# A change to a kernel

A Trainium2 kernel in raw Bass. Each change is traced through the code before it is run; then its result is given, and at the end why.

## The inputs

From the reference program:

~~~python
D_MODEL = 2048
BATCH = 1
SEQ = 256
DEPTH = 1
CHUNK = 64
RET_WIDTH = D_MODEL // 2
ATT_WIDTH = D_MODEL - RET_WIDTH
RET_HEADS = 8
ATT_HEADS = 8
RET_HEAD_DIM = RET_WIDTH // RET_HEADS
ATT_HEAD_DIM = ATT_WIDTH // ATT_HEADS
MIX_WIDTH = RET_WIDTH + ATT_WIDTH
IN_WIDTH = 4 * RET_WIDTH + 3 * ATT_WIDTH
LEFT_CHUNKS = 8
BAND = (LEFT_CHUNKS + 1) * CHUNK
REL_CLIP = 128
REL_SIZE = (CHUNK - 1) + REL_CLIP + 1
D_FF = 4 * D_MODEL
ROPE_BASE = 10000.0
EPS = 1e-6
GN_EPS = 1e-5
kernel_name = "hymba_retention_chunkattn_sqrelu_block"
_drawn_inputs = setup_inputs
def setup_inputs(seed: int = 0) -> dict:
    key = jax.random.key(seed)
    ks = jax.random.split(key, 12)
    f32 = jnp.float32
    nrm = lambda k, shape, scale: jax.random.normal(k, shape, f32) * scale
    return {
        "x": jax.random.normal(ks[0], (BATCH, SEQ, D_MODEL), f32),
        "norm1_g": 1.0 + nrm(ks[1], (DEPTH, D_MODEL), 0.05),
        "w_in": nrm(ks[2], (DEPTH, D_MODEL, IN_WIDTH), D_MODEL ** -0.5),
        "ret_norm_g": 1.0 + nrm(ks[3], (DEPTH, RET_WIDTH), 0.05),
        "q_norm_g": 1.0 + nrm(ks[4], (DEPTH, ATT_HEAD_DIM), 0.05),
        "k_norm_g": 1.0 + nrm(ks[5], (DEPTH, ATT_HEAD_DIM), 0.05),
        "rel_bias": nrm(ks[6], (DEPTH, ATT_HEADS, REL_SIZE), 0.2),
        "w_out": nrm(ks[7], (DEPTH, MIX_WIDTH, D_MODEL), MIX_WIDTH ** -0.5),
        "norm2_g": 1.0 + nrm(ks[8], (DEPTH, D_MODEL), 0.05),
        "w_ff1": nrm(ks[9], (DEPTH, D_MODEL, D_FF), D_MODEL ** -0.5),
        "w_ff2": nrm(ks[10], (DEPTH, D_FF, D_MODEL), D_FF ** -0.5),
    }
def setup_inputs(seed=0):
    import zlib
    import numpy as np
    out = dict(_drawn_inputs(seed))
    spreads = {}
    factors = {'ret_norm_g': 2.876, 'q_norm_g': 8.0, 'k_norm_g': 8.0, 'rel_bias': 3.01}
    for name, (base, spread) in spreads.items():
        noise = np.random.default_rng([zlib.crc32(name.encode()), seed]).standard_normal(out[name].shape)
        drawn = base * np.exp(spread * noise) if base else spread * noise
        out[name] = __import__('jax').numpy.asarray(drawn.astype(out[name].dtype))
    for name, factor in factors.items():
        out[name] = (out[name] * factor).astype(out[name].dtype)
    return out
~~~

## The kernel

This version passes the check below. Parts that the changes do not touch are left out, as marked.

~~~python
from contextlib import ExitStack
import numpy as np
import concourse.bass as bass
from concourse import mybir
P = 128
D_MODEL, SEQ, CHUNK = 2048, 256, 64
HEADS, HD = 8, 128
D_FF = 4 * D_MODEL
REL_CLIP = 128
EPS, GN_EPS = 1e-6, 1e-5
ROPE_BASE = 10000.0
MT = SEQ // P
KT = D_MODEL // P
N_ATT, N_RET, N = 3 * HD, 4 * HD, 512
SLAB_KT = 4
SLABS = KT // SLAB_KT
PIECES = 8
PIECE_KT = KT // PIECES
# ... lines 19 to 31 stand in the diff
G_LAST = G_OUT + OUT_GROUPS - 2
RING = 3
RAW = 5
# ... lines 35 to 47 left out
def hybrid_block(nc, x, x_cols, w_att, w_ret, w_out, w_up, w_down, gains, rel_windows, rope_cos, rope_sin, decay, out):
    f32, f32r = mybir.dt.float32, mybir.dt.float32r
    ALU, ACT, AX = mybir.AluOpType, mybir.ActivationFunctionType, mybir.AxisListType
    with ExitStack() as ctx:
        def sb(name, shape, dt=f32):
            return ctx.enter_context(nc.sbuf_tensor(name, shape, dt))
        def sem(name):
            return ctx.enter_context(nc.semaphore(name))
        base = (nc.sbuf_base + 31) // 32 * 32
        arena = sb("arena", [P, 204 * 256])
        def at(name, kb, shape, dt=f32):
            return nc.alloc_sbuf_tensor_at(name, shape, dt, offset=base + int(kb * 1024))
        xs = at("xs", 0, [P, MT, D_MODEL])
# ... lines 61 to 66 left out
        raw = at("raw", 152, [P, RAW, SLAB_KT * N])
        hid = at("hid", 192, [P, MT, N])
# ... lines 69 to 87 left out
        junk = at("junk", 200, [P, N])
# ... lines 89 to 92 left out
        ss = sb("ss", [P, MT, OUT_GROUPS])
# ... lines 94 to 96 left out
        ss2 = sb("ss2", [P, MT, OUT_GROUPS])
        ms2 = sb("ms2", [P, MT])
# ... lines 99 to 104 stand in the diff
        a_qk = at("a_qk", 147, [P, MT, 2 * HD])
        a_qT = at("a_qT", 149, [P, SEQ])
        a_kT = at("a_kT", 150, [P, SEQ])
# ... lines 108 to 114 left out
        a_pT = at("a_pT", 198.5, [P, SCORE_COLS])
        rp = at("r_proj", 51, [P, MT, N_RET])
# ... lines 117 to 126 left out
        r_eg = at("r_eg", 94.5, [P, MT, HD])
        r_sg = at("r_sg", 95.5, [P, MT, HD])
        r_gate = at("r_gate", 96.5, [P, MT, HD])
        r_z = at("r_z", 97.5, [P, MT, HD])
        r_zn = at("r_zn", 98.5, [P, MT, HD])
        xc = [at(f"xc{b}", (200, 48, 52, 56)[b], [P, SLAB_KT * SEQ])[:] for b in range(SLABS)]
        acc = [[ctx.enter_context(nc.psum_tensor(f"acc{p}{m}", [P, N], f32)) for m in range(MT)] for p in range(2)]
        bankA, bankB, bankC, bankD = [ctx.enter_context(nc.psum_tensor(f"bank{b}", [P, N], f32)) for b in "ABCD"]
        bH, bY, bZ, bW = acc[1][0], acc[1][1], acc[0][0], acc[0][1]
        bX, bF, bT = bankC, bankD, [bankA, bankB]
        x_in = [sem(f"x_in{c}") for c in range(OUT_GROUPS)]
        xc_in = [None] * FINE + [sem(f"xc_in{q}") for q in range(FINE, PIECES)]
        half_in = [None] + [sem(f"half_in{s}") for s in range(1, SLABS)]
        x_tile_in = [sem(f"x_tile_in{k}") for k in range(2 * FINE)]
        w_tile_in = [sem(f"w_tile_in{k}") for k in range(2 * FINE - 1)]
# ... lines 142 to 146 left out
        xc_hi = sem("xc_hi")
        xc_lo = sem("xc_lo")
        bias_in = [sem(f"bias_in{i}") for i in range(BLOCKS)]
        slab_in = [sem(f"slab_in{s}") for s in range(SLABS)]
# ... lines 151 to 157 left out
        ident_ok = sem("ident_ok")
        half_ok = sem("half_ok")
# ... lines 160 to 166 stand in the diff
        ms2_ok = sem("ms2_ok")
        me2_ok = sem("me2_ok")
# ... lines 169 to 252 left out
        def piece(buffer, q, first, last):
            start = q % SLOTS * PIECE_KT * N
# ... lines 255 to 260 stand in the diff
            if p < 0:
                return w_out, OUT_GROUPS - 2
            g, c = p // 4, 2 * (p % 2)
            return (w_up, 4 * g + c) if kind(p) == "U" else (w_down, 4 * g + c)
        def sources(p):
            order = [(p - 1, "Z1")]
# ... lines 267 to 288 left out
            return plan
        def slab_no(p, step):
# ... lines 291 to 305 stand in the diff
            return plan, free
# ... lines 307 to 314 stand in the diff
            if p < 0:
                return 1, ("Z1", "Z2", "H1", "H2").index(name)
            first, second = (3, 2) if kind(p) == "D" else (2, 3)
            return {"a": (0, 0), "b": (1, 0), "e": (0, 1), "d": (1, 1), "Z1": (1, first), "Z2": (1, second),
                    "H1": (0, first), "H2": (0, second)}[name]
# ... lines 320 to 339 left out
        def _(sp):
# ... lines 341 to 349 left out
            def load_in(i, name):
                r, _, after = IN_PLAN[i, name]
                if after >= 0:
                    sp.wait_ge(lo_done, 2 * after + 2)
                if name[0] in "IJ":
                    row, table, n = ((2 * i + (name[0] == "J")) * SLABS + int(name[1])) * P, w_att, N_ATT
                else:
                    c, k = {"a": (0, 0), "b": (1, 0), "e": (0, 1), "d": (1, 1), "Z1": (1, 2), "Z2": (1, 3),
                            "H1": (0, 2), "H2": (0, 3)}[name]
                    row, table, n = ((2 * i + c) * SLABS + k) * P, w_ret, N_RET
                sp.dma_start(raw[:, r, 0:SLAB_KT * n], table[row:row + P, :]).then_inc(in_raw[r], 16)
            def load_decay(u):
                if u >= 2:
                    sp.wait_ge(r_sT_ok, u - 1)
                sp.dma_start(dec[:, u % 2, :], decay[:, RET_ORDER[u], :]).then_inc(decay_in[u % 2], 16)
            def load_bias(i):
                pair = slice(2 * i, 2 * i + 2)
                sp.dma_start(bias[:, pair, :], rel_windows[:, pair, :]).then_inc(bias_in[i], 16)
            half_x, half_w = PIECE_KT * SEQ, PIECE_KT * N_ATT
            x_pieces = x_cols.rearrange("p k t -> p (k t)")
            for k in range(2 * FINE):
                sp.dma_start(xc[0][:, k * SEQ:(k + 1) * SEQ],
                             x_pieces[:, k * SEQ:(k + 1) * SEQ]).then_inc(x_tile_in[k], 16)
                if k >= 2:
# ... lines 374 to 406 stand in the diff
                    elif name == "J1":
                        load_decay(2 * i)
                    elif name == "Z1":
                        load_decay(2 * i + 1)
            load_group(G_OUT, w_out, 0, N)
            sp.wait_ge(piece_used, in_first(BLOCKS - 1, "P3") + 2)
            for c in range(OUT_GROUPS):
                sp.dma_start(xs[:, :, c * N:(c + 1) * N], x_rows[:, :, c * N:(c + 1) * N]).then_inc(x_in[c], 16)
            for c in range(1, OUT_GROUPS - 1):
                load_group(G_OUT + c, w_out, c, N)
            for p in range(PAIRS + 1):
                for owner, name in sources(p):
# ... lines 419 to 421 left out
                    if pieces:
                        sp.wait_ge(lo_done, 8 * G_LAST + pieces)
                    elif after >= 0:
                        sp.wait_ge(slab_lo, after + 1)
                    row = ((first + c) * SLABS + k) * P
# ... lines 427 to 439 left out
        def _(pool):
# ... lines 441 to 454 left out
            def add_ret(i, into, c, k, done, count):
                row = ((2 * i + c) * SLABS + k) * P
# ... lines 457 to 487 left out
        def _(pe):
# ... lines 489 to 528 left out
            def att_scores(h):
# ... lines 530 to 532 left out
                nc.tensor.matmul(bankA[:, P:P + SEQ], a_qT[:, P:SEQ], a_kT[:, 0:SEQ],
                                 start=True, stop=True).then_inc(a_scores, 1)
            def att_PT(h):
                pe.wait_ge(a_p_ok, h + 1)
                for b in range(3):
                    mm = nc.tensor.transpose(bankB[:, b * P:(b + 1) * P], a_p[:, b * P:(b + 1) * P], ident[:])
# ... lines 539 to 546 stand in the diff
                first, second = ret_banks(u)
                for m in range(MT):
                    nc.tensor.transpose(first[:, tile_cols(m)], r_qk[:, m, 0:HD], ident[:])
                for m in range(MT):
                    mm = nc.tensor.transpose(second[:, tile_cols(m)], r_qk[:, m, HD:2 * HD], ident[:])
# ... lines 552 to 610 left out
            def tile_piece(q):
                for t in (2 * q, 2 * q + 1):
                    o = t % 2
                    cols = piece(w_hi, q, o * N_ATT, (o + 1) * N_ATT)
# ... lines 615 to 619 left out
                    pe.wait_ge(xc_lo, t + 1)
# ... lines 621 to 629 left out
            def in_piece(q):
                if q < FINE:
                    tile_piece(q)
                    return
                i, step, half = in_step(q)
# ... lines 635 to 642 stand in the diff
                    for t in tiles:
                        fresh = step in ("I0", "J0", "Q1", "P5") and t == 0
                        wide = N if fresh else n
# ... lines 646 to 653 stand in the diff
                        nc.tensor.matmul(bank[:, 0:n], stationary(step, m, t)[1], piece(w_hi, q, start, start + n),
                                         start=False, stop=False, skip_group_check=True)
                pe.wait_ge(lo_done, q + 1)
                for bank, m in banks:
                    for t in tiles:
                        start = (t - 2 * half) * n
# ... lines 660 to 666 left out
            for w in range(WARM_UP):
                bank = (bankD, bZ, bW)[max(0, w - WARM_UP + 3)]
                nc.tensor.matmul(bank[:, N_ATT:N], ident[:], ident[:], start=True, stop=True)
            work = {}
# ... lines 671 to 677 stand in the diff
                at_piece(i, 36, ret_scores, 2 * i)
                at_piece(i, 37, ret_y, 2 * i)
                at_piece(i + 1, 1, ret_ZT, 2 * i)
                late = i == BLOCKS - 1
# ... lines 682 to 707 left out
            def product(p, step, form, bank, first=False):
# ... lines 709 to 716 left out
                for t in range(SLAB_KT):
                    cols = slice(t * N, (t + 1) * N)
# ... lines 719 to 723 left out
                for t in range(SLAB_KT):
                    cols = slice(t * N, (t + 1) * N)
# ... lines 726 to 728 left out
            def last_slab(p, step):
                form = REST + (0 if place(p, step)[1] == 2 else MT)
                s, half = slab_no(p, step), N // 2
                pe.wait_ge(slab_lo, s + 1)
                wh, wl = w_hi[:, ring(s)], w_lo[:, ring(s)]
                for m, bank, first, end in ((0, bH, 0, N), (1, bY, 0, half), (1, bX, half, N)):
                    for t in range(SLAB_KT):
                        cols = slice(t * N + first, t * N + end)
# ... lines 737 to 850 left out
        def _(act):
            def hi_piece(g, q, n):
                if q % 2 == 0:
                    act.wait_ge(slab_in[q // 2], 16 * (g - G_OUT) + 32)
                act.wait_ge(piece_used, 8 * g + q + 1 - SLOTS)
                nc.scalar.activation(piece(w_hi, q, 0, PIECE_KT * n),
                                     raw[:, q // 2, (q % 2) * PIECE_KT * n:(q % 2 + 1) * PIECE_KT * n],
                                     ACT.Copy).then_inc(hi_done, 1)
# ... lines 859 to 865 stand in the diff
                elif half == 0 and step == "P6":
                    act.wait_ge(in_summed, 2 * i + 2)
                elif half == 0 and step == "P7":
                    act.wait_ge(in_b, 16 * i + 16)
                elif half == 0 and step == "P4":
# ... lines 871 to 876 left out
                nc.scalar.activation(piece(w_hi, q, 0, n), raw[:, r, half * n:(half + 1) * n], ACT.Copy).then_inc(hi_done, 1)
# ... lines 878 to 885 left out
            def evacuate(closing, last, banks, dst, n):
                act.wait_ge(rstd1_ok, 1)
                for m in range(MT):
                    if m == 0:
                        act.wait_ge(m0_done, closing)
                    else:
                        act.wait_ge(piece_used, last + 1)
                    nc.scalar.activation(dst[:, m, :], banks[m][:, 0:n], ACT.Copy,
# ... lines 894 to 906 stand in the diff
                act.wait_ge(a_T, h + 1)
                nc.scalar.activation(a_qT[:], bankA[:, 0:SEQ], ACT.Copy, scale=gq[:, 0:1]).then_inc(a_qT_ok, 1)
                nc.scalar.activation(a_kT[:], bankB[:, 0:SEQ], ACT.Copy,
                                     scale=gv[:, GV_K:GV_K + 1]).then_inc(a_kT_ok, 1)
            def att_exp(h):
# ... lines 912 to 915 left out
            def att_pT(h):
                act.wait_ge(a_PT, h + 1)
                nc.scalar.activation(a_pT[:], bankB[:, 0:SCORE_COLS], ACT.Copy).then_inc(a_pT_ok, 1)
            def att_mix(h):
                act.wait_ge(a_pv, h + 1)
                nc.scalar.activation(zT_hi[:, HEADS + h, :], bankA[:, 0:SEQ], ACT.Copy).then_inc(a_mix_hi, 1)
            def ret_proj(u):
# ... lines 923 to 933 left out
            def ret_scale(u):
                act.wait_ge(r_z_ok, u + 1)
                act.wait_ge(r_rs_ok, u + 1)
                for m in range(MT):
                    ins = nc.scalar.activation(r_zn[:, m, :], r_z[:, m, :], ACT.Copy, scale=r_rs[:, m:m + 1])
                ins.then_inc(r_zn_ok, 1)
            def ret_mix(u):
                h = RET_ORDER[u]
                act.wait_ge(r_ZT, u + 1)
                nc.scalar.activation(zT_hi[:, h, :], ret_banks(u)[0][:, 0:SEQ], ACT.Copy,
                                     scale=gv[:, GV_RET + h:GV_RET + h + 1]).then_inc(r_mix_hi, 1)
            def keep_in_q1(i):
                act.wait_ge(piece_used, in_first(i, "Q1") + 2)
# ... lines 947 to 949 left out
            def keep_in_p5(i):
                act.wait_ge(piece_used, in_first(i, "P5") + 2)
# ... lines 952 to 954 left out
            def set_y(i):
                act.wait_ge(w_set, i + 1)
                act.wait_ge(acc_read_act, 8 * i + 4)
                nc.scalar.activation(bY[:], bX[:], ACT.Copy).then_inc(y_set, 1)
            def set_h(i):
                act.wait_ge(q1_kept, i + 1)
                act.wait_ge(acc_read_act, 8 * i + 3)
                nc.scalar.activation(bH[:], in_q1[:], ACT.Copy).then_inc(h_set, 1)
            def s_hi(f):
                act.wait_ge(ms_ok, 1)
                act.wait_ge(s_mix_ok, f + 1)
                nc.scalar.activation(sf_hi[:, f, :], s_mix[:, f, :], ACT.Copy).then_inc(sf_hi_ok, 1)
            def x_hi(e):
                if e >= FINE:
                    act.wait_ge(xc_in[e], 16)
                for k in range(2 * e, 2 * e + 2):
                    x_tile_hi(k)
            def x_tile_hi(k):
                nc.scalar.activation(hT_hi[:, k, :], xc[k // SLAB_KT][:, (k % SLAB_KT) * SEQ:(k % SLAB_KT + 1) * SEQ],
                                     ACT.Copy, scale=gv[:, GV_NORM1 + k:GV_NORM1 + k + 1]).then_inc(xc_hi, 1)
            nc.scalar.dma_start(gv[:], gains).then_inc(gains_in, 16)
            for t in range(2):
                nc.scalar.dma_start(raw[:, 0, t * N_ATT:(t + 1) * N_ATT],
                                    w_att[0:P, t * N_ATT:(t + 1) * N_ATT]).then_inc(w_tile_in[t], 16)
# ... lines 979 to 981 left out
            for t in range(2 * FINE):
                act.wait_ge(x_tile_in[t], 16)
                x_tile_hi(t)
                if t == 2 * FINE - 1:
                    act.wait_ge(slab_in[0], 16)
                else:
                    act.wait_ge(w_tile_in[t], 16)
                nc.scalar.activation(piece(w_hi, t // 2, t % 2 * N_ATT, (t % 2 + 1) * N_ATT),
                                     raw[:, 0, t * N_ATT:(t + 1) * N_ATT],
                                     ACT.Copy).then_inc(hi_done if t % 2 else tile_hi, 1)
            def squares(m, c, sums, before, spare=junk[:]):
                if before:
# ... lines 994 to 1037 stand in the diff
                at_piece(i + 1, 0, ret_scale, u)
                at_piece(i + 1, 1, ret_mix, u)
                at_piece(i + 1, 0 if late else 2, ret_exp, u + 1)
                at_piece(i + 1, 1 if late else 3, ret_qT, u + 1)
                at_piece(i + 1, 4 if late else 6, ret_scale, u + 1)
# ... lines 1043 to 1050 stand in the diff
                    hi_piece(G_OUT, nxt - 8 * G_OUT, N)
                if q == PIECES:
# ... lines 1053 to 1055 left out
            group(G_OUT, N, N, {j: work.get(8 * G_OUT + j, []) for j in range(PIECES)})
# ... lines 1057 to 1099 left out
                    act.wait_ge(x_stage, 2 * c + m + 1)
                    x_hi_of(REST + 2 * (c - 2) + m, sx[:, 3 + m if c == 2 else m, :])
# ... lines 1102 to 1108 stand in the diff
                                       6: [lambda: hi_slab(0)], 7: [lambda: hi_slab(1)]})
            def relu(u, n):
                if n % 2 == 0:
                    act.wait_ge(half_used, 2 * u + 2 + n // 2)
                else:
                    act.wait_ge(slab_used, slab_no(u, "H2" if n >= 2 else "Z2") + 1)
                if up_block(u, n) >= 2:
                    act.wait_ge(hid_tr, up_block(u, n) - 1)
                nc.scalar.activation(hid[:, n % 2, :], (bZ, bW, bH, bY)[n][:], ACT.Relu,
                                     scale=rstd2[:, n % 2:n % 2 + 1]).then_inc(relu_ok, 1)
            def square(u, n):
                act.wait_ge(relu_ok, up_block(u, n) + 1)
                nc.scalar.activation(hid[:, n % 2, :], hid[:, n % 2, :], ACT.Square).then_inc(hid_ok, 1)
            def keep_q1(p):
                act.wait_ge(slab_used, slab_no(p, "Q1") + 1)
# ... lines 1124 to 1230 left out
        def _(dve):
# ... lines 1232 to 1238 left out
            def in_sum(i, other, read):
# ... lines 1240 to 1243 left out
            def set_z(i):
# ... lines 1245 to 1248 left out
            def set_w(i):
# ... lines 1250 to 1270 left out
            def s_second():
# ... lines 1272 to 1274 left out
            def s_third():
# ... lines 1276 to 1291 left out
            def att_mean_squares(h):
                dve.wait_ge(a_ss_ok, h + 1)
                nc.vector.tensor_scalar(a_ms[:], a_ss[:], EPS, None, ALU.add).then_inc(a_ms_ok, 1)
            def att_norm(h):
                dve.wait_ge(a_rs_ok, h + 1)
# ... lines 1297 to 1303 stand in the diff
                dve.wait_ge(mask_ok, h // 2 + 1)
                dve.wait_ge(a_scores, h + 1)
                hb = bias[:, h, :]
                nc.vector.tensor_tensor(a_s[:, 0:P], bankA[:, 0:P], hb[:, P:2 * P], ALU.add)
                nc.vector.tensor_tensor(a_s[:, P:P + SEQ], bankA[:, P:P + SEQ], hb, ALU.add).then_inc(a_s_ok, 1)
                dve.wait_ge(a_s_ok, h + 1)
                nc.vector.tensor_reduce(a_mx[:, 0:1], a_s[:, 0:P], AX.X, ALU.max)
                nc.vector.tensor_reduce(a_mx[:, 1:2], a_s[:, P:P + SEQ], AX.X, ALU.max).then_inc(a_mx_ok, 1)
                dve.wait_ge(a_mx_ok, h + 1)
                nc.vector.tensor_scalar(a_nmx[:], a_mx[:], -1.0, None, ALU.mult).then_inc(a_nmx_ok, 1)
            def att_probs(h):
# ... lines 1315 to 1318 left out
                nc.vector.tensor_scalar(a_p[:, P:P + SEQ], a_e[:, P:P + SEQ], a_rc[:, 1:2], None,
                                        ALU.mult).then_inc(a_p_ok, 1)
            def att_mix(h):
# ... lines 1322 to 1324 left out
            def ret_rotate(u):
                dve.wait_ge(rope_in, 2 * 16)
                dve.wait_ge(acc_read_act, 8 * (u // 2) + 6 + 2 * (u % 2))
                for m in range(MT):
# ... lines 1329 to 1332 left out
                    for half in range(2):
# ... lines 1334 to 1336 left out
                        ins = nc.vector.tensor_tensor(dst, src, sin.to_broadcast([P, 2, HD // 2]), ALU.mult)
# ... lines 1338 to 1354 left out
            def ret_norm(u):
                bank = ret_banks(u)[1]
                dve.wait_ge(r_y, u + 1)
                for m in range(MT):
                    ins = nc.vector.bn_stats(r_st[:, m, :], bank[:, tile_cols(m)])
# ... lines 1360 to 1363 left out
                for m in range(MT):
                    ins = nc.vector.bn_aggr(r_mv[:, m, :], r_st[:, m, :])
# ... lines 1366 to 1369 left out
                for m in range(MT):
                    ins = nc.vector.scalar_tensor_tensor(out=r_z[:, m, :], in0=bank[:, tile_cols(m)],
# ... lines 1372 to 1374 left out
            def ret_mix(u):
                h = RET_ORDER[u]
                dve.wait_ge(r_mix_hi, u + 1)
                nc.vector.scalar_tensor_tensor(out=zT_lo[:, h, :], in0=ret_banks(u)[0][:, 0:SEQ],
                                               scalar=gv[:, GV_RET + h:GV_RET + h + 1],
                                               in1=zT_hi[:, h, :].bitcast(f32),
                                               op0=ALU.mult, op1=ALU.subtract).then_inc(r_mix_lo, 1)
            def x_lo(e):
                for k in range(2 * e, 2 * e + 2):
                    x_tile_lo(k)
            def x_tile_lo(k):
                dve.wait_ge(xc_hi, k + 1)
                nc.vector.scalar_tensor_tensor(
                    out=hT_lo[:, k, :], in0=xc[k // SLAB_KT][:, (k % SLAB_KT) * SEQ:(k % SLAB_KT + 1) * SEQ],
                    scalar=gv[:, GV_NORM1 + k:GV_NORM1 + k + 1], in1=hT_hi[:, k, :].bitcast(f32),
                    op0=ALU.mult, op1=ALU.subtract).then_inc(xc_lo, 1)
            dve.wait_ge(gains_in, 16)
            nc.vector.tensor_scalar(gq[:], gv[:, GV_Q:GV_Q + 1], HD ** -0.5, None, ALU.mult).then_inc(gq_ok, 1)
            for t in range(2 * FINE):
                x_tile_lo(t)
                cols = slice(t * N_ATT, (t + 1) * N_ATT)
                hi = piece(w_hi, t // 2, t % 2 * N_ATT, (t % 2 + 1) * N_ATT)
                dve.wait_ge(hi_done if t % 2 else tile_hi, t // 2 + 1)
# ... lines 1398 to 1441 stand in the diff
                at_piece(i, 36, ret_decay, u)
                at_piece(i, 37, ret_norm, u)
                at_piece(i + 1, 0, ret_rotate, u + 1)
# ... lines 1445 to 1449 left out
                at_piece(i + 1, 3 if late else 5, ret_norm, u + 1)
# ... lines 1451 to 1458 stand in the diff
                    lo_piece(G_OUT, nxt - 8 * G_OUT, N)
                for f in work.get(q, ()):
                    f()
            group(G_OUT, N, N, {j: work.get(8 * G_OUT + j, []) for j in range(PIECES)})
            def add_to_stream(g, par, c):
                dve.wait_ge(x_in[c], 32)
                for m in range(MT):
                    if m == 0:
                        dve.wait_ge(m0_done, 4 * BLOCKS + g - G_OUT + 1)
                    else:
                        dve.wait_ge(piece_used, 8 * g + 8)
                    cols = xs[:, m, c * N:(c + 1) * N]
                    nc.vector.tensor_tensor(cols, acc[par][m][:], cols, ALU.add).then_inc(acc_read_dve, 1)
# ... lines 1472 to 1526 left out
            group(G_OUT + 2, N, None, {0: [lambda: add_to_stream(G_OUT + 1, 1, 1)], 2: [x_forms_second],
# ... lines 1528 to 1534 stand in the diff
            def add_bank(p, n):
                if n % 2 == 0:
                    dve.wait_ge(half_used, 2 * p + 2 + n // 2 if p >= 0 else 1)
                else:
                    dve.wait_ge(slab_used, slab_no(p, "H2" if n >= 2 else "Z2") + 1)
                c = 2 * (p % 2) + (n < 2) if p >= 0 else OUT_GROUPS - 1
                if p < 0:
                    dve.wait_ge(x_in[c], 32)
                cols = xs[:, n % 2, c * N:(c + 1) * N]
                nc.vector.tensor_tensor(cols, (bZ, bW, bH, bY)[n][:], cols, ALU.add).then_inc(acc_read_dve, 1)
            def seed_z(p):
                dve.wait_ge(p5_ok, p + 1)
                dve.wait_ge(slab_used, slab_no(p, "P6") + 1)
                bank_read(dve, p - 1, 0)
                nc.vector.tensor_tensor(bZ[:], p5[:], bX[:], ALU.subtract).then_inc(z_seed, 1)
# ... lines 1550 to 1654 left out
    half = HD // 2
# ... lines 1656 to 1700 left out
~~~

## The check

Each version is built for the chip and then run in the instruction-level simulator with its race detector on. The run must end, and the outputs must be finite and agree with the reference within bounds. A version can fail by a data race, a semaphore race, a deadlock, NaN or inf, wrong values, a read of memory that it has not written, or a refusal by the build. The simulator fills memory that was never written with NaN and refuses most reads of bytes that still belong to an earlier tile. The race detector takes semaphore waits and drains, with what follows from them, as order. Queue order serves between TensorE's matmuls and transposes, except in the row-tile case below; on another engine it does not order a compute instruction's write after an earlier compute instruction's read, whatever the distance. It also counts as data races, when nothing orders them, two engines on one PSUM bank and 32-partition quadrant, reads included; two matmuls from different row tiles of one tiling mode into one bank and quadrant; and two Pool instructions in which different Q7 cores both read or both write the same 16 partitions, the cores being counted from each operand's start partition. A wait on an engine's compute instruction covers its earlier compute instructions. Most reads of SBUF or PSUM bytes last written under another tensor's name are refused, padding included.

## Change 1, to the kernel above

~~~diff
--- before.py
+++ after.py
@@ -19,13 +19,17 @@
 SLOTS = 4
 AHEAD = 2
 OUT_GROUPS = D_MODEL // N
-WARM_UP = 7
+WARM_UP = 12
 FINE = 2
 FF_ROUNDS = D_FF // D_MODEL
 BLOCKS = HEADS // 2
-STEPS = "I0 I1 I2 I3 J0 Q1 J1 P5 J2 P6 J3 P7 P3 Z1 Q2 Z2 P4 H1 H2".split()
-LOADS = "I0 I1 I2 I3 J0 a J1 b J2 d J3 Z1 e Z2 H1 H2".split()
-IN_PIECES = 2 * len(STEPS)
+STEPS = ["I0 J0 I1 J1 I2 Q1 J2 P5 I3 P6 J3 P7 P3 Z1 Q2 Z2 P4 H1 H2".split()] + [
+    "I0 I1 I2 I3 J0 Q1 J1 P5 J2 P6 J3 P7 P3 Z1 Q2 Z2 P4 H1 H2".split()] * (BLOCKS - 1)
+LOADS = ["I0 J0 I1 J1 I2 a J2 b I3 d J3 Z1 e Z2 H1 H2".split()] + [
+    "I0 I1 I2 I3 J0 a b J1 J2 d J3 Z1 e Z2 H1 H2".split()] * (BLOCKS - 1)
+LEAD = LOADS[0][:SLABS]
+X_AT = {2: 2, 3: 3, 8: 4, 9: 5, 14: 6, 15: 7}
+IN_PIECES = 2 * len(STEPS[0])
 G_OUT = BLOCKS * IN_PIECES // PIECES
 RET_ORDER = [h + 1 - 2 * (h % 2) for h in range(HEADS)]
 SCORE_COLS = SEQ + P
@@ -99,6 +103,7 @@
         me2 = sb("me2", [P, MT])
         rstd2 = sb("rstd2", [P, MT])
         ap_ = at("a_proj", 144, [P, MT, N_ATT])
+        ap_first = at("a_proj_first", 51, [P, MT, N_ATT])
         a_ss = sb("a_ss", [P, 2 * MT])
         a_ms = sb("a_ms", [P, 2 * MT])
         a_rs = sb("a_rs", [P, 2 * MT])
@@ -160,7 +165,6 @@
         gq_ok = sem("gq_ok")
         mask_ok = sem("mask_ok")
         squared = sem("squared")
-        squared_dve = sem("squared_dve")
         ms_ok = sem("ms_ok")
         me_ok = sem("me_ok")
         rstd1_ok = sem("rstd1_ok")
@@ -255,6 +259,8 @@
             return buffer[:, start + first:start + last]
         def tile_cols(m):
             return slice(m * P, (m + 1) * P)
+        def att_rows(h):
+            return ap_ if h else ap_first
         def kind(p):
             return "R" if p < 0 else "UUDD"[p % 4]
         def weights(p):
@@ -291,15 +297,15 @@
             return SLAB_NO[p, step]
         PLAN = raw_plan()
         def in_slab(i, step):
-            return len(STEPS) * i + STEPS.index(step)
+            return len(STEPS[0]) * i + STEPS[i].index(step)
         def in_first(i, step):
             return 2 * in_slab(i, step)
         def in_plan():
             free, uses, plan = {r: -1 for r in range(RAW)}, {r: 0 for r in range(RAW)}, {}
             for i in range(BLOCKS):
-                for name in LOADS:
+                for name in LOADS[i]:
                     r = min(free, key=lambda r: free[r])
-                    if i > 0 or name[0] != "I":
+                    if i > 0 or name not in LEAD:
                         uses[r] += 1
                     plan[i, name] = (r, 16 * uses[r], free[r])
                     free[r] = in_slab(i, LAST_READ.get(name, name))
@@ -307,8 +313,8 @@
         IN_PLAN, IN_FREE = in_plan()
         def in_step(q):
             s, half = divmod(q, 2)
-            i, n = divmod(s, len(STEPS))
-            return i, STEPS[n], half
+            i, n = divmod(s, len(STEPS[0]))
+            return i, STEPS[i][n], half
         def in_cols(step):
             return N_ATT if step[0] in "IJ" else N
         def place(p, name):
@@ -374,33 +380,43 @@
                     sp.dma_start(raw[:, 0, k * N_ATT:(k + 1) * N_ATT],
                                  w_att[0:P, k * N_ATT:(k + 1) * N_ATT]).then_inc(
                                      slab_in[0] if k == 2 * FINE - 1 else w_tile_in[k], 16)
-            for q in range(FINE, PIECES):
+            def load_x(q):
                 s, o = q // 2, q % 2
                 sp.dma_start(xc[s][:, o * half_x:(o + 1) * half_x],
                              x_pieces[:, q * half_x:(q + 1) * half_x]).then_inc(xc_in[q], 16)
-                sp.dma_start(raw[:, s, o * half_w:(o + 1) * half_w],
-                             w_att[s * P:(s + 1) * P, o * half_w:(o + 1) * half_w]).then_inc(
-                                 slab_in[s] if o else half_in[s], 16)
+            for s in range(1, SLABS):
+                row = ((LEAD[s][0] == "J") * SLABS + int(LEAD[s][1])) * P
+                for o in range(2):
+                    sp.dma_start(raw[:, s, o * half_w:(o + 1) * half_w],
+                                 w_att[row:row + P, o * half_w:(o + 1) * half_w]).then_inc(
+                                     slab_in[s] if o else half_in[s], 16)
+                    if s == 1:
+                        load_x(2 + o)
+            load_x(4)
+            load_x(5)
+            for name in ("I2", "a", "J2"):
+                load_in(0, name)
+            load_x(6)
+            load_x(7)
+            load_in(0, "b")
             x_rows = x.rearrange("b (m p) d -> p (b m) d", p=P)
             for c in range(OUT_GROUPS):
                 sp.dma_start(xs[:, :, c * N:(c + 1) * N], x_rows[:, :, c * N:(c + 1) * N]).then_inc(x_in[c], 16)
                 if c == 0:
-                    load_in(0, "J0")
-            for name in LOADS[5:8]:
-                load_in(0, name)
-            load_in(0, LOADS[8])
+                    load_in(0, "I3")
+                elif c == 1:
+                    load_in(0, "d")
+            load_in(0, "J3")
             load_bias(0)
-            for name in LOADS[9:11]:
-                load_in(0, name)
             sp.dma_start(cosb[:], rope_cos.rearrange("(m p) d -> p m d", p=P)).then_inc(rope_in, 16)
             sp.dma_start(sinb[:], rope_sin.rearrange("(m p) d -> p m d", p=P)).then_inc(rope_in, 16)
             sp.wait_ge(xc_lo, KT)
             load_decay(0)
             load_decay(1)
-            for name in LOADS[11:]:
+            for name in LOADS[0][11:]:
                 load_in(0, name)
             for i in range(1, BLOCKS):
-                for name in LOADS:
+                for name in LOADS[i]:
                     load_in(i, name)
                     if name == "I0":
                         load_bias(i)
@@ -539,8 +555,9 @@
                 mm.then_inc(a_PT, 1)
             def att_pv(h):
                 pe.wait_ge(a_pT_ok, h + 1)
-                nc.tensor.matmul(bankA[:, 0:SEQ], ap_[:, 0, 2 * HD:3 * HD], a_pT[:, 0:SEQ], start=True, stop=False)
-                nc.tensor.matmul(bankA[:, P:SEQ], ap_[:, 1, 2 * HD:3 * HD], a_pT[:, SEQ:SEQ + P],
+                v = [att_rows(h)[:, m, 2 * HD:3 * HD] for m in range(MT)]
+                nc.tensor.matmul(bankA[:, 0:SEQ], v[0], a_pT[:, 0:SEQ], start=True, stop=False)
+                nc.tensor.matmul(bankA[:, P:SEQ], v[1], a_pT[:, SEQ:SEQ + P],
                                  start=False, stop=True).then_inc(a_pv, 1)
             def ret_T(u):
                 pe.wait_ge(r_qk_ok, u + 1)
@@ -635,8 +652,8 @@
                 n, banks = in_cols(step), in_banks(step)
                 tiles = [2 * half, 2 * half + 1]
                 pe.wait_ge(hi_done, q + 1)
-                if i == 0 and step[0] == "I":
-                    pe.wait_ge(xc_hi, 2 * q + 2)
+                if i == 0 and step[0] in "IJ":
+                    pe.wait_ge(xc_hi, SLAB_KT * int(step[1]) + 2 * half + 2)
                 for bank, m in banks:
                     if half == 0:
                         in_free(i, step, m)
@@ -646,8 +663,8 @@
                         start = (t - 2 * half) * n
                         nc.tensor.matmul(bank[:, 0:wide], stationary(step, m, t)[0], piece(w_hi, q, start, start + wide),
                                          start=fresh, stop=False, skip_group_check=True)
-                if i == 0 and step[0] == "I":
-                    pe.wait_ge(xc_lo, 2 * q + 2)
+                if i == 0 and step[0] in "IJ":
+                    pe.wait_ge(xc_lo, SLAB_KT * int(step[1]) + 2 * half + 2)
                 for bank, m in banks:
                     for t in tiles:
                         start = (t - 2 * half) * n
@@ -671,7 +688,8 @@
             def at_piece(i, pos, f, *args):
                 work.setdefault(IN_PIECES * i + pos, []).append(lambda: f(*args))
             for i in range(BLOCKS):
-                for h, places in ((2 * i, (13, 15, 20, 22) if i else (14, 16, 20, 22)), (2 * i + 1, (27, 28, 31, 33))):
+                for h, places in ((2 * i, (13, 15, 20, 22) if i else (23, 25, 27, 28)),
+                                  (2 * i + 1, (27, 28, 31, 33) if i else (30, 31, 33, 34))):
                     for pos, f in zip(places, (att_T, att_scores, att_PT, att_pv)):
                         at_piece(i, pos, f, h)
                 at_piece(i, 35, ret_T, 2 * i)
@@ -859,7 +877,7 @@
             def in_hi(q):
                 i, step, half = in_step(q)
                 r, loaded, _ = IN_PLAN[i, READ_AT.get(step, step)]
-                if i == 0 and step[0] == "I":
+                if i == 0 and step in LEAD:
                     act.wait_ge(slab_in[q // 2] if half else half_in[q // 2], 16)
                 elif half == 0 and step == "P5":
                     act.wait_ge(in_summed, 2 * i + 1)
@@ -894,13 +912,15 @@
                                          scale=rstd1[:, m:m + 1]).then_inc(acc_read_act, 1)
             def att_proj(h):
                 i, step = h // 2, "IJ"[h % 2] + "3"
-                evacuate(4 * i + 1 + h % 2, in_first(i, step) + 1, (bH, bY) if h % 2 else (bZ, bW), ap_, N_ATT)
+                if h == 0:
+                    act.wait_ge(xc_lo, 3 * SLAB_KT)
+                evacuate(4 * i + 1 + h % 2, in_first(i, step) + 1, (bH, bY) if h % 2 else (bZ, bW), att_rows(h), N_ATT)
             def att_squares(h):
                 act.wait_ge(acc_read_act, 8 * (h // 2) + 2 + 2 * (h % 2))
                 for m in range(MT):
                     for s in range(2):
                         i = 2 * m + s
-                        ins = nc.scalar.activation(junk[:, i * HD:(i + 1) * HD], ap_[:, m, s * HD:(s + 1) * HD],
+                        ins = nc.scalar.activation(junk[:, i * HD:(i + 1) * HD], att_rows(h)[:, m, s * HD:(s + 1) * HD],
                                                    ACT.Square, scale=HD ** -0.5, accum_out=a_ss[:, i:i + 1])
                 ins.then_inc(a_ss_ok, 1)
             def att_qT(h):
@@ -994,44 +1014,55 @@
                     act.wait_ge(squared, before)
                 nc.scalar.activation(spare, xs[:, m, c * N:(c + 1) * N], ACT.Square, scale=D_MODEL ** -0.5,
                                      accum_out=sums[:, m, c:c + 1]).then_inc(squared, 1)
-            def x_squares_first():
-                act.wait_ge(x_in[0], 16)
-                for m in range(MT):
-                    squares(m, 0, ss, m)
-            def x_squares():
-                act.wait_ge(x_in[1], 16)
-                for m in range(MT):
-                    squares(m, 1, ss, MT + m)
-                for c in range(2, OUT_GROUPS):
-                    act.wait_ge(x_in[c], 16)
-                    squares(0, c, ss, MT + c)
+            def x_squares(c):
+                act.wait_ge(x_in[c], 16)
+                for m in range(MT):
+                    squares(m, c, ss, MT * c + m)
             work = {}
             def at_piece(i, pos, f, *args):
                 work.setdefault(IN_PIECES * i + pos, []).append(lambda: f(*args))
-            at_piece(0, 5, x_squares_first)
-            at_piece(0, PIECES - 1, x_squares)
-            for f, pos in enumerate((9, 10, 13, 14)):
+            for f, pos in enumerate((9, 11, 18, 20)):
                 at_piece(0, pos, s_hi, f)
+            for c, pos in enumerate((13, 14, 15, 16)):
+                at_piece(0, pos, x_squares, c)
             for i in range(BLOCKS):
                 h, u, late = 2 * i, 2 * i, i == BLOCKS - 1
-                b = int(i > 0)
-                at_piece(i, (9, 8)[b], att_proj, h)
-                at_piece(i, (10, 9)[b], att_squares, h)
-                at_piece(i, 12, keep_in_q1, i)
-                at_piece(i, (14, 13)[b], att_qT, h)
-                at_piece(i, 16, keep_in_p5, i)
-                at_piece(i, 17, att_exp, h)
-                at_piece(i, 20, att_pT, h)
-                at_piece(i, 22, att_mix, h)
-                at_piece(i, 22, att_proj, h + 1)
-                at_piece(i, 24, set_y, i)
-                at_piece(i, 24, att_squares, h + 1)
-                at_piece(i, 25, set_h, i)
-                at_piece(i, 27, att_qT, h + 1)
-                at_piece(i, 29, att_exp, h + 1)
-                at_piece(i, 31, att_pT, h + 1)
-                at_piece(i, 32, ret_proj, u)
-                at_piece(i, 33, att_mix, h + 1)
+                if i == 0:
+                    at_piece(i, 12, keep_in_q1, i)
+                    at_piece(i, 16, keep_in_p5, i)
+                    at_piece(i, 18, att_proj, h)
+                    at_piece(i, 19, att_squares, h)
+                    at_piece(i, 22, att_proj, h + 1)
+                    at_piece(i, 23, att_qT, h)
+                    at_piece(i, 24, set_y, i)
+                    at_piece(i, 25, set_h, i)
+                    at_piece(i, 25, att_squares, h + 1)
+                    at_piece(i, 26, att_exp, h)
+                    at_piece(i, 27, att_pT, h)
+                    at_piece(i, 28, att_mix, h)
+                    at_piece(i, 30, att_qT, h + 1)
+                    at_piece(i, 32, att_exp, h + 1)
+                    at_piece(i, 32, ret_proj, u)
+                    at_piece(i, 33, att_pT, h + 1)
+                    at_piece(i, 34, att_mix, h + 1)
+                else:
+                    at_piece(i, 8, att_proj, h)
+                    at_piece(i, 9, att_squares, h)
+                    at_piece(i, 12, keep_in_q1, i)
+                    at_piece(i, 13, att_qT, h)
+                    at_piece(i, 16, keep_in_p5, i)
+                    at_piece(i, 17, att_exp, h)
+                    at_piece(i, 20, att_pT, h)
+                    at_piece(i, 22, att_mix, h)
+                    at_piece(i, 22, att_proj, h + 1)
+                    at_piece(i, 24, set_y, i)
+                    at_piece(i, 24, att_squares, h + 1)
+                    at_piece(i, 25, set_h, i)
+                    at_piece(i, 27, att_qT, h + 1)
+                    at_piece(i, 29, att_exp, h + 1)
+                    at_piece(i, 31, att_pT, h + 1)
+                    at_piece(i, 32, ret_proj, u)
+                    at_piece(i, 33, att_mix, h + 1)
                 at_piece(i, 34, ret_exp, u)
                 at_piece(i, 35, ret_qT, u)
                 at_piece(i + 1, 0, ret_proj, u + 1)
@@ -1043,8 +1074,8 @@
                 at_piece(i + 1, 5 if late else 7, ret_mix, u + 1)
             for q in range(8 * G_OUT):
                 nxt = q + AHEAD
-                if nxt < PIECES:
-                    x_hi(nxt)
+                if nxt in X_AT:
+                    x_hi(X_AT[nxt])
                 if nxt < 8 * G_OUT:
                     in_hi(nxt)
                 else:
@@ -1102,7 +1133,7 @@
             def stream_squares(c):
                 act.wait_ge(acc_read_dve, 2 * c + 2)
                 for m in range(MT):
-                    squares(m, c, ss2, MT + OUT_GROUPS + MT * c + m, hid[:, 0, :])
+                    squares(m, c, ss2, MT * OUT_GROUPS + MT * c + m, hid[:, 0, :])
             group(G_OUT + 1, N, N, {2: [x_forms_first, lambda: stream_squares(0)]})
             group(G_OUT + 2, N, None, {2: [x_forms_second], 3: [x_forms_third], 4: [x_forms_fourth],
                                        5: [lambda: stream_squares(1)],
@@ -1297,7 +1328,8 @@
                 for m in range(MT):
                     for s in range(2):
                         i = 2 * m + s
-                        ins = nc.vector.tensor_scalar(a_qk[:, m, s * HD:(s + 1) * HD], ap_[:, m, s * HD:(s + 1) * HD],
+                        ins = nc.vector.tensor_scalar(a_qk[:, m, s * HD:(s + 1) * HD],
+                                                      att_rows(h)[:, m, s * HD:(s + 1) * HD],
                                                       a_rs[:, i:i + 1], None, ALU.mult)
                 ins.then_inc(a_qk_ok, 1)
             def att_bias_max(h):
@@ -1398,44 +1430,54 @@
                 nc.vector.tensor_tensor(piece(w_lo, t // 2, t % 2 * N_ATT, (t % 2 + 1) * N_ATT), raw[:, 0, cols],
                                         hi.bitcast(f32), ALU.subtract).then_inc(lo_done if t % 2 else tile_lo, 1)
             def x_mean_squares():
-                for c in range(2, OUT_GROUPS):
-                    dve.wait_ge(x_in[c], 16)
-                    cols = xs[:, 1, c * N:(c + 1) * N]
-                    nc.vector.tensor_tensor_reduce(rp[:, c % MT, :], cols, cols, 1.0 / D_MODEL, 0.0,
-                                                   ALU.mult, ALU.add, ss[:, 1, c:c + 1]).then_inc(squared_dve, 1)
-                dve.wait_ge(squared_dve, OUT_GROUPS - 2)
-                dve.wait_ge(squared, MT + OUT_GROUPS)
+                dve.wait_ge(squared, MT * OUT_GROUPS)
                 nc.vector.tensor_reduce(ms[:], ss[:], AX.X, ALU.add).then_inc(ms_ok, 1)
                 dve.wait_ge(ms_ok, 1)
                 nc.vector.tensor_scalar(me[:], ms[:], EPS, None, ALU.add).then_inc(me_ok, 1)
             work = {}
             def at_piece(i, pos, f, *args):
                 work.setdefault(IN_PIECES * i + pos, []).append(lambda: f(*args))
-            for pos, b in ((3, 1), (4, 3), (5, 0), (5, 2)):
+            for pos, b in ((2, 1), (3, 3), (4, 0), (5, 2)):
                 at_piece(0, pos, s_first, b)
-            at_piece(0, 6, s_second)
-            at_piece(0, 7, x_mean_squares)
-            at_piece(0, 7, s_third)
-            for f, pos in enumerate((10, 12, 15, 18)):
+            at_piece(0, 7, s_second)
+            at_piece(0, 17, s_third)
+            for f, pos in enumerate((10, 12, 19, 21)):
                 at_piece(0, pos, s_lo, f)
             for i in range(BLOCKS):
                 h, u, late = 2 * i, 2 * i, i == BLOCKS - 1
-                b = int(i > 0)
-                at_piece(i, (10, 9)[b], in_sum, i, "b", "Q1")
-                at_piece(i, (11, 10)[b], att_mean_squares, h)
-                at_piece(i, (12, 11)[b], att_norm, h)
-                at_piece(i, 14, in_sum, i, "d", "P5")
-                at_piece(i, (16, 15)[b], att_bias_max, h)
-                at_piece(i, 18, att_probs, h)
-                at_piece(i, 20, set_z, i)
-                at_piece(i, 22, att_mix, h)
-                at_piece(i, 23, set_w, i)
-                at_piece(i, 24, att_mean_squares, h + 1)
-                at_piece(i, 25, att_norm, h + 1)
-                at_piece(i, 28, att_bias_max, h + 1)
-                at_piece(i, 30, att_probs, h + 1)
-                at_piece(i, 33, ret_rotate, u)
-                at_piece(i, 33, att_mix, h + 1)
+                if i == 0:
+                    at_piece(i, 11, in_sum, i, "b", "Q1")
+                    at_piece(i, 15, in_sum, i, "d", "P5")
+                    at_piece(i, 16, x_mean_squares)
+                    at_piece(i, 20, set_z, i)
+                    at_piece(i, 20, att_mean_squares, h)
+                    at_piece(i, 21, att_norm, h)
+                    at_piece(i, 23, set_w, i)
+                    at_piece(i, 25, att_bias_max, h)
+                    at_piece(i, 26, att_probs, h)
+                    at_piece(i, 27, att_mean_squares, h + 1)
+                    at_piece(i, 28, att_norm, h + 1)
+                    at_piece(i, 28, att_mix, h)
+                    at_piece(i, 31, att_bias_max, h + 1)
+                    at_piece(i, 32, att_probs, h + 1)
+                    at_piece(i, 33, ret_rotate, u)
+                    at_piece(i, 34, att_mix, h + 1)
+                else:
+                    at_piece(i, 9, in_sum, i, "b", "Q1")
+                    at_piece(i, 10, att_mean_squares, h)
+                    at_piece(i, 11, att_norm, h)
+                    at_piece(i, 14, in_sum, i, "d", "P5")
+                    at_piece(i, 15, att_bias_max, h)
+                    at_piece(i, 18, att_probs, h)
+                    at_piece(i, 20, set_z, i)
+                    at_piece(i, 22, att_mix, h)
+                    at_piece(i, 23, set_w, i)
+                    at_piece(i, 24, att_mean_squares, h + 1)
+                    at_piece(i, 25, att_norm, h + 1)
+                    at_piece(i, 28, att_bias_max, h + 1)
+                    at_piece(i, 30, att_probs, h + 1)
+                    at_piece(i, 33, ret_rotate, u)
+                    at_piece(i, 33, att_mix, h + 1)
                 at_piece(i, 34, ret_rotated, u)
                 at_piece(i, 35, ret_kT, u)
                 at_piece(i, 35, ret_sigmoid, u)
@@ -1451,8 +1493,8 @@
                 at_piece(i + 1, 5 if late else 7, ret_mix, u + 1)
             for q in range(8 * G_OUT):
                 nxt = q + AHEAD
-                if nxt < PIECES:
-                    x_lo(nxt)
+                if nxt in X_AT:
+                    x_lo(X_AT[nxt])
                 if nxt < 8 * G_OUT:
                     in_lo(nxt)
                 else:
@@ -1528,7 +1570,7 @@
                                        3: [x_forms_third], 4: [x_forms_fourth],
                                        6: [lambda: lo_slab(0)], 7: [lambda: lo_slab(1)]})
             def stream_mean_squares():
-                dve.wait_ge(squared, MT + OUT_GROUPS + MT * OUT_GROUPS)
+                dve.wait_ge(squared, 2 * MT * OUT_GROUPS)
                 nc.vector.tensor_reduce(ms2[:], ss2[:], AX.X, ALU.add).then_inc(ms2_ok, 1)
                 dve.wait_ge(ms2_ok, 1)
                 nc.vector.tensor_scalar(me2[:], ms2[:], EPS, None, ALU.add).then_inc(me2_ok, 1)
~~~

### Trace

1. The hunks in order.
 - Constants: WARM_UP 7 to 12. STEPS and LOADS become per-block lists. LEAD (I0 J0 I1 J1) and X_AT are new.
 - Buffers: `ap_first` at 51 KiB, [P, 2, 384]. Semaphore `squared_dve` removed. `att_rows(h)` picks `ap_first` for h = 0.
 - `in_slab`, `in_plan`, `in_step`: indexed by block.
 - SP: new order of loads into `raw` 0 to 4, `xc` and `xs`.
 - PE: `att_pv` reads `att_rows`; waits on `xc_hi`/`xc_lo` follow the step's number; new places for the attention of block 0.
 - ACT: `in_hi` tests LEAD; `att_proj` waits on `xc_lo` 12; `x_squares(c)` does both m at pieces 13 to 16; `s_hi` at 9, 11, 18, 20; `x_hi` by X_AT; `stream_squares` counts from 8.
 - DVE: `att_norm` reads `att_rows`; `x_mean_squares` waits on `squared` 8 and moves from piece 7 to 16; `s_third` 7 to 17; `s_lo` at 10, 12, 19, 21; `x_lo` by X_AT; the second-norm wait becomes 16.

2. Block 0 raw plan. I0, J0, I1, J1 take r = 0, 1, 2, 3 with uses 0, matching `raw[:, s, ...]` for s = 1 to 3 and `raw[:, 0]` for I0. Their frees are slabs 0, 1, 2, 3. I2 takes r4, after = -1. Then `a` takes r0 and waits `lo_done` 2; J2 takes r1 and waits 4; `b` takes r2 and waits 6; I3 takes r3 and waits 8. The SP code issues I2, a, J2, b, I3, d, J3, which is LOADS[0][4:11], and then LOADS[0][11:]. The orders agree. The table row for J0 is (1*4+0)*P, the same as `load_in`'s (2*0+1)*SLABS+0. It closes.

3. Does any SP wait stand before an x piece that its release needs? x pieces 6 and 7 follow J2, which needs `lo_done` 4: pieces 0 to 3, slabs I0 and J0. x pieces 2 to 5 are issued earlier, before any of these waits. `b` needs `lo_done` 6, slab I1 done, all loaded. No cycle here.

4. Are the x tiles cast before use? I1 is slab 2, q = 4, 5, and needs `xc_hi` 4*1+0+2 = 6, then 8. x pieces 2 and 3 are cast at nxt = 2 and 3, giving tiles up to 8. I2 is slab 4, q = 8, 9, needing 10 and 12; x pieces 4 and 5 go at nxt = 8, 9. I3 is slab 8, q = 16, 17, needing 14 and 16; x pieces 6 and 7 go at nxt = 14, 15. Closed by `xc_hi` counting one per tile.

5. `ap_first`: 2*384*4 = 3072 bytes, 51 to 54 KiB. It overlaps xc[1] (48 to 52) and xc[2] (52 to 56). Tiles 4 to 11 lie there. ACT writes `ap_first` at piece 18 after `act.wait_ge(xc_lo, 3 * SLAB_KT)` = 12, so DVE has finished tile 11, and each DVE read waited on that tile's `xc_hi`. The cast reads are covered. Other readers of `xc`, if any, are in lines left out.

6. Squares. The count after x_squares(3) is 8: `before` = 2c + m runs 0 to 7. Stream squares run `before` = 8 + 2c + m, ending at 16, which `2 * MT * OUT_GROUPS` expects. All sums ss[:, m, c] are written. The arithmetic closes.

7. Who releases whom around `ms_ok`? The increment is on `nc.vector.tensor_reduce(ms[:], ss[:], AX.X, ALU.add).then_inc(ms_ok, 1)`, behind `dve.wait_ge(squared, MT * OUT_GROUPS)`, i.e. 8. `squared` is incremented by `squares`, an ACT function. Its first-norm calls are in `x_squares`, placed by `for c, pos in enumerate((13, 14, 15, 16))`. So `squared` reaches 8 only after ACT has passed piece 16.

8. Who waits for `ms_ok` on ACT? `s_hi` begins with `act.wait_ge(ms_ok, 1)`, and no hunk touches it. Its places are (9, 11, 18, 20): s_hi(0) at piece 9, s_hi(1) at piece 11. Is piece 9 really ahead of piece 13 on ACT? `at_piece` files work under IN_PIECES * i + pos, and for i = 0 that is pos; the ACT loop walks q upward. The line that drains `work` in the ACT loop is left out, but the DVE twin prints `for f in work.get(q, ())`. The wait and later activations are on one in-order instruction stream, so x_squares(0) cannot be issued while s_hi(0) waits.

9. Could `ms_ok` be met otherwise? DVE waits on it itself (`dve.wait_ge(ms_ok, 1)`) to order the read of `ms` after the reduce. A second increment elsewhere that nothing orders with the reduce's or with the wait would make that wait ambiguous. The old order was consistent: squares at ACT 5 and 7, mean squares at DVE 7, s_hi at 9. After the change the cycle is: ACT at piece 9 waits for `ms_ok` 1; DVE at piece 16 must issue it after `squared` 8; `squared` stands at 0 because ACT's squares come at pieces 13 to 16. Moreover DVE itself at piece 10 runs `s_lo(0)`, which takes the residue of a high part ACT has not written.

10. Does anything in the run depend on ACT after piece 9? ACT at loop q = 9 has issued `in_hi` up to nxt = 11. From `hi_done` 12 on, PE's `pe.wait_ge(hi_done, q + 1)` for q = 12 is never met. All engines then stop.

11. Remaining places. `att_proj(0)` at 18 follows I3 (q = 16, 17) with closing 1 and last 17. J3 in block 0 is slab 10, q = 20, 21, and `att_proj(1)` is at 22, consistent. For later blocks the loads put `b` before J1; the last reads of `a` and `b` are in lines left out, so the ring cannot be fully replayed. The larger WARM_UP picks bankD for w = 0 to 9 (w - 9 ≤ 0), then bZ and bW, writing columns N_ATT to N as before.

12. Weighing. The faults that remain possible sit in lines left out; the cycle of steps 7 to 9 is in printed lines and does not depend on timing. ACT waits at piece 9 for a semaphore whose producer needs ACT work of pieces 13 to 16. The forecast is a deadlock, before later accesses can matter.

Verdict before the run: it deadlocks (chance of passing: 4 in 100).

### Result

The version deadlocked.

~~~text
DeadlockException: Deadlock detected!
simulate(): machine quiescent with 9 timeline(s) still parked — deadlock:
  Core 0: ACT waits for DVE, DVE waits for ACT.
  Core 0: ACT is stuck at I-7001 (EventSemaphore, just before kernel.py:986): ms_ok (Sem148) is 0 and must be >= 1. DVE I-8931 (TensorReduce, kernel.py:1434) would add 1, but comes 17 instructions after I-8899, where DVE is stuck.
  Core 0: DVE is stuck at I-8899 (TensorTensor, kernel.py:1267): hi_done (Sem136) is 12 and must be >= 13. ACT I-7005 (Activation, kernel.py:895) would add 1, but comes 3 instructions after I-7001, where ACT is stuck; 163 more instructions would add to it.
  Core 0: PE is stuck at I-912 (EventSemaphore, just before kernel.py:664): hi_done (Sem136) is 12 and must be >= 13. ACT I-7005 (Activation, kernel.py:895) would add 1, but comes 3 instructions after I-7001, where ACT is stuck; 163 more instructions would add to it.
  Core 0: SP is stuck at I-140 (DMACopy, kernel.py:366): lo_done (Sem137) is 12 and must be >= 14. DVE I-8899 (TensorTensor, kernel.py:1267) would add 1, but DVE is stuck at it; 163 more instructions would add to it.
  Core 0: PL is stuck at I-589 (TensorTensor, kernel.py:464): me_ok (Sem149) is 0 and must be >= 1. DVE I-8933 (TensorScalarPtr, kernel.py:1436) would add 1, but comes 18 instructions after I-8899, where DVE is stuck.
~~~

## Trying a fix

Steps 7 to 9 found it: ms_ok 0 of 1 parks ACT in s_hi(0), and hi_done 12 of 13 parks DVE and PE. Squares and mean must precede s_hi(0), yet let P5 (q = 14) have its form; the second form's ms_ok wait closes alike.

~~~diff
--- before.py
+++ after.py
@@ -1022,7 +1022,7 @@
             def at_piece(i, pos, f, *args):
                 work.setdefault(IN_PIECES * i + pos, []).append(lambda: f(*args))
-            for f, pos in enumerate((9, 11, 18, 20)):
+            for f, pos in enumerate((14, 15, 18, 20)):
                 at_piece(0, pos, s_hi, f)
-            for c, pos in enumerate((13, 14, 15, 16)):
+            for c, pos in enumerate((10, 11, 12, 13)):
                 at_piece(0, pos, x_squares, c)
             for i in range(BLOCKS):
@@ -1442,5 +1442,5 @@
             at_piece(0, 7, s_second)
             at_piece(0, 17, s_third)
-            for f, pos in enumerate((10, 12, 19, 21)):
+            for f, pos in enumerate((14, 15, 19, 21)):
                 at_piece(0, pos, s_lo, f)
             for i in range(BLOCKS):
@@ -1449,5 +1449,5 @@
                     at_piece(i, 11, in_sum, i, "b", "Q1")
                     at_piece(i, 15, in_sum, i, "d", "P5")
-                    at_piece(i, 16, x_mean_squares)
+                    at_piece(i, 13, x_mean_squares)
                     at_piece(i, 20, set_z, i)
                     at_piece(i, 20, att_mean_squares, h)
~~~

ACT squares at 10 to 13, DVE reduces at 13, and the first two forms follow at 14 and 15. ACT's in_hi(18) at 16 is the first to need piece 14 used, so P5 gets its form in time. The x_in loads need at most lo_done 10. The risks are the left-out bodies of s_second and s_third, the place of s_mix, and a fault in the later attention schedule that the deadlock hid. Chance of passing: 70 in 100.

The patched version failed with a data race.

~~~text
PsumBankConflict: PSUM bank conflict (core 0): PE WRITE(bankA) and the earlier Activation READ(bankA) both use PSUM bank 4, partitions 0-31, and nothing orders them: the earlier instruction is Activation instruction #87 and engine PE is only synchronized with Activation instructions through #86. Two engines may not access one 2048-byte PSUM bank within the same 32-partition quadrant at the same time, reads included and whether or not their bytes overlap (here partitions 0-127 on Activation and 0-127 on PE): the bank is one single-ported RAM per partition and the hardware does not arbitrate. On trn2 the NEFF runs to completion and NRT reports TRAINIUM_NC_ERROR_TYPE_PSUM_COLLISION (NRT_EXEC_COMPLETED_WITH_ERR, code 1004), a colliding read can return corrupted data and a colliding Activation or DVE write is mostly dropped; measured for every pairing of a PE write, an Activation read or write and a DVE read or write in one block, clean across quadrants and across banks. Order the two with a semaphore wait, or put them on different banks. (neuron-cc's scheduler fences such pairs, in a pas
~~~

### A second try, on top of the first

The deadlock of the first try is gone; a fault that it hid now shows. ACT #87 reads bankA and PE is ordered only through #86. By recount, likely #86 is in_hi(30) and #87 att_mix(0), both at ACT piece 28; PE's att_T(1), at piece 30, likely writes bankA after waiting on a_qk_ok 2. The old block 0 ran DVE att_mix(0) at 22, behind a_mix_hi, and att_norm(1) at 25, so that a_qk_ok covered both reads of bankA. The change files both at 28, att_norm first, so a_qk_ok can rise before either read. A repair has to restore that order. Exchanging the two filings does it for the ACT and the DVE read with no new semaphore. At 34 att_mix(1) is already filed before ret_rotated, and the retention hand-over needs no edit.

~~~diff
--- before.py
+++ after.py
@@ -1457,6 +1457,6 @@
                     at_piece(i, 26, att_probs, h)
                     at_piece(i, 27, att_mean_squares, h + 1)
+                    at_piece(i, 28, att_mix, h)
                     at_piece(i, 28, att_norm, h + 1)
-                    at_piece(i, 28, att_mix, h)
                     at_piece(i, 31, att_bias_max, h + 1)
                     at_piece(i, 32, att_probs, h + 1)
~~~

a_qk_ok 2 now follows DVE att_mix(0), which waits on a_mix_hi, so PE's att_T(1) comes after both reads of bankA. No cycle arises: a_mix_hi 1 needs att_pv(0) at PE piece 28, and that piece needs lo_done 29, which DVE gives at loop 26, while att_T(1) comes only at 30. Left-out waits around the moved block 0 attention, and the later blocks' new load order, remain the risk. Chance of passing: 73 in 100.

The patched version passed the check.

The run confirms that nothing that the check tests fails once DVE's `att_mix(0)` precedes `att_norm(1)`; the patched version was not run on a chip. Which instruction ACT #87 is, what `att_T` waits for and the slot release of `in_hi(18)` rest on left-out lines. The patch cures both faults. It gives up the early `s_hi` of pieces 9 and 11 and keeps `att_norm(1)` behind `att_mix(0)`. No run tested the four moves of the first try singly.

## Why change 1 failed

A wait on an in-order engine can be met only by work that does not itself need a later instruction of that engine. Before the change, ACT's squares at pieces 5 and 7 and DVE's mean at 7 stood ahead of `s_hi` at 9. The printed lines do not show why `s_hi` waits on `ms_ok`; the patch keeps that wait.

The second fault has its own rule: two engines on one PSUM bank and quadrant, reads included, need a wait between them, as the Trainium skill's PSUM page also asks. A wait on a compute instruction's semaphore orders only what its producer had behind it: earlier compute instructions of its engine and what they had waited for. Filing a reader after that producer drops the reader from this order, and it is then safe only if another wait covers it.

A chip would hang as well on the first fault (not run): the code makes each engine wait on the other's later instruction, and the Trainium skill's hang page lists unsatisfiable semaphore waits as a cause.

The trace in hindsight. The forecast of a deadlock was right, and steps 7 to 9 decided it. The message confirms step 10's `hi_done` of 12 and PE's wait for 13. It places DVE at the low part of piece 12, ahead of the `s_lo(0)` that step 9 mentions. Step 8 inferred ACT's draining of `work` from the DVE twin, since the line is left out, so step 12's claim that the cycle is in printed lines went too far; the message settles it, with ACT held before the cast that would make 13. The deadlock hid a second fault, in block 0's attention: step 11 compared places there, but not the order of the two DVE entries filed at piece 28. The doubts of steps 5 and 11, about left-out readers of `xc` and the last reads of `a` and `b`, turned into no failure: the patched version leaves those lines alone and passed.

To carry over. When a schedule change moves the producers of a semaphore to later pieces, list every wait on it, including those in functions the change does not touch, and compare piece numbers on each in-order engine around the whole chain. Where two entries land on one piece, compare their order too: a later wait may have covered one through the other.
